# A change to a kernel

A Trainium2 kernel in raw Bass. Each change is traced through the code before it is run; then its result is given, and at the end why.

## The inputs

From the reference program:

~~~python
D_MODEL = 1024
BATCH = 1
SEQ = 1024
DEPTH = 1
CHUNK = 64
Q_BLOCK = 128
PLE_DIM = 256
D_FF = 4 * D_MODEL
EPS = 1e-6
GLA_HEADS = 4
GLA_DK = D_MODEL // 16
GLA_DV = D_MODEL // 8
GLA_GATE_RANK = 16
GLA_TAU = 16.0
GLA_WIDTH = GLA_HEADS * GLA_DV
MLA_HEADS = 8
MLA_NOPE = 64
MLA_ROPE = 32
MLA_V = 64
MLA_QK = MLA_NOPE + MLA_ROPE
MLA_Q_RANK = 256
MLA_KV_RANK = 128
MLA_WIDTH = MLA_HEADS * MLA_V
ROPE_THETA = 10000.0
D_MIX = GLA_WIDTH + MLA_WIDTH
IN_SPLITS = (GLA_HEADS * GLA_DK, GLA_HEADS * GLA_DK, GLA_WIDTH, GLA_GATE_RANK,
             GLA_WIDTH, MLA_Q_RANK, MLA_KV_RANK, MLA_ROPE)
D_IN = (GLA_HEADS * GLA_DK * 2 + GLA_WIDTH * 2 + GLA_GATE_RANK
        + MLA_Q_RANK + MLA_KV_RANK + MLA_ROPE)
CTX_LEN = 256
GRID_W = 64
N_MIXERS = 3
N_ATTN = (DEPTH + 2) // N_MIXERS
N_FNET = (DEPTH + 1) // N_MIXERS
N_RWKV = DEPTH // N_MIXERS
NORM_EPS = 1e-6
DA_HEADS = 8
DA_HEAD_DIM = D_MODEL // DA_HEADS // 2
ROPE_BASE = 10000.0
SUBLN_EPS = 1e-5
FN_GROUPS = 8
def setup_inputs(seed=0):
    out = dict(first_inputs(seed))
    for name, value in second_inputs(seed + 1).items():
        if name != "x":
            out[name + "_2"] = value
    return out
def setup_inputs(seed=0):
    import zlib
    import numpy as np
    out = dict(_drawn_inputs(seed))
    spreads = {}
    factors = {'gla_gate_b': 3.049,
     'mla_q_norm': 7.237,
     'mla_kv_norm': 3.843,
     'qk_norm_q': 6.832,
     'qk_norm_k': 6.745,
     'ple_norm': 4.795,
     'b_ple_gate': 4.874,
     'ctx_2': 8.0,
     'c_ctx_2': 7.507,
     'norm_gain_2': 8.0,
     'ada_b_2': 8.0,
     'final_gain_2': 7.722,
     'da_lam_q_2': 8.0,
     'da_lam_k_2': 8.0,
     'da_subln_gain_2': 22.15}
    for name, (base, spread) in spreads.items():
        noise = np.random.default_rng([zlib.crc32(name.encode()), seed]).standard_normal(out[name].shape)
        drawn = base * np.exp(spread * noise) if base else spread * noise
        out[name] = jnp.asarray(drawn.astype(out[name].dtype))
    for name, factor in factors.items():
        out[name] = (out[name] * factor).astype(out[name].dtype)
    return out
~~~

## The kernel

This version passes the check below. Parts that the changes do not touch are left out, as marked.

~~~python
from contextlib import ExitStack
import concourse.bass as bass
from concourse import mybir
F32 = mybir.dt.float32
F32R = mybir.dt.float32r
I32 = mybir.dt.int32
ALU = mybir.AluOpType
ACT = mybir.ActivationFunctionType
AX = mybir.AxisListType
P = 128
S = 1024
D = 1024
TT = S // P
KT = D // P
# ... lines 15 to 19 left out
GH, GDK, GDV, GR = 4, 64, 128, 16
MH, MNOPE, MROPE, MV, MQK = 8, 64, 32, 64, 96
MQR, MKVR = 256, 128
DH, DD = 8, 64
# ... lines 24 to 27 left out
class Tiles:
    def __init__(self):
        self.halves = [None, None]
    def __getitem__(self, at):
        rows, k, cols = at
        half, i = divmod(k, KT // 2)
        return self.halves[half][rows, i, cols]
class Chip:
# ... lines 36 to 46 left out
    def banks(self, name, ctx, n=8):
# ... lines 48 to 52 left out
    def renew_semaphores(self):
        nc, used = self.nc, self.used
        with nc.Block() as block:
            @block.gpsimd
            def _(pool):
                numbers = sorted(s.num for s in used)
                at = 0
                for i in range(1, len(numbers) + 1):
                    if i == len(numbers) or numbers[i] != numbers[i - 1] + 1:
                        nc.gpsimd.sem_clear(range(numbers[at], numbers[i - 1] + 1))
                        at = i
# ... lines 64 to 69 left out
    c.sums = c.sb("sums", [P, TT])
# ... lines 71 to 92 left out
    per = TT // HALVES
    return [([(c.H[:, t, :], load[t * P:(t + 1) * P, :] if load is not None else None)
              for t in range(h * per, (h + 1) * per)], gain, bias, (c.Xhi, c.Xlo), h * NCOL) for h in range(HALVES)]
def norm_transpose(nc, chip, name, parts):
    c = chip
    tiles = [x for part in parts for x in part[0]]
# ... lines 99 to 101 left out
    with ExitStack() as ctx:
# ... lines 103 to 108 left out
        banks = c.banks(f"{name}_ps", ctx)
# ... lines 110 to 118 left out
        def bank_of(n):
            h, k = divmod(n, KT)
            tile_list, gain, bias, out, at = parts[h]
            width = len(tile_list) * P
            return banks[n % 8][:, 0:width], k, slice(at, at + width), gain, bias, out
# ... lines 124 to 143 left out
        def _(pool):
            for h in range(len(parts)):
                cols = slice(first[h], first[h + 1])
# ... lines 147 to 194 left out
class Weights:
# ... lines 196 to 211 left out
    def load_chunk(self, sp, n):
# ... lines 213 to 215 left out
        at = 0
        for piece in (ap if isinstance(ap, list) else [ap]):
            w = piece.shape[1]
            sp.dma_start(self.stage[:, n % SLOTS, at:at + w], piece).then_inc(self.loaded[n % SLOTS], 16)
            at += w
# ... lines 221 to 265 left out
        banks = c.banks(f"{name}_ps", ctx)
# ... lines 267 to 323 left out
def latent_prepare(nc, chip, a, d):
# ... lines 325 to 328 left out
    with ExitStack() as ctx:
# ... lines 330 to 357 left out
        banks = c.banks("mp_ps", ctx)
# ... lines 359 to 375 left out
        def _(sp):
# ... lines 377 to 379 left out
            sp.dma_start(gq[:], a["qk_norm_q"].to_broadcast([P, MQK])).then_inc(loaded, 16)
            sp.dma_start(gk[:], a["qk_norm_k"].to_broadcast([P, MQK])).then_inc(loaded, 16)
            sp.dma_start(pos_i[:], a["positions"][0].rearrange("(t p) -> p t", p=P)).then_inc(loaded, 16)
            sp.dma_start(freq[:], a["inv_freq"].to_broadcast([P, 16])).then_inc(loaded, 16)
            for n, rows in enumerate(w_rows):
                sp.dma_start(w_f[:, n, 0:rows.shape[1]], rows).then_inc(wloaded[n], 16)
            for t in range(TT):
# ... lines 387 to 389 left out
                for q in range(2):
                    sp.wait_ge(lo_ready, 4 * t + 2 * (q + 1))
                    cols = slice(t * P, (t + 1) * P)
# ... lines 393 to 399 left out
        def _(pool):
# ... lines 401 to 406 left out
            for n, rows in enumerate(w_rows):
                w = rows.shape[1]
# ... lines 409 to 421 left out
        def _(act):
# ... lines 423 to 431 left out
            for n, rows in enumerate(w_rows):
                act.wait_ge(wloaded[n], 16)
                nc.scalar.activation(w_dst[n][0], w_f[:, n, 0:rows.shape[1]], ACT.Copy).then_inc(w_hi_ready, 1)
# ... lines 435 to 479 left out
        def _(dve):
# ... lines 481 to 488 left out
            step(nc.vector.tensor_tensor(ang[:], pos[:].unsqueeze(2).to_broadcast([P, TT, 16]),
                                         freq[:].unsqueeze(1).to_broadcast([P, TT, 16]), ALU.mult))
# ... lines 491 to 542 left out
            def norm_rope(t):
# ... lines 544 to 547 left out
                for g in range(2):
                    hs = slice(4 * g, 4 * g + 4)
                    nc.vector.tensor_tensor(nrm[:, b, 0, hs], bank[g][:, 0:QW].rearrange("p (h n) -> p h n", h=4),
                                            rs[:, 0, hs].unsqueeze(2).to_broadcast([P, 4, MQK]), ALU.mult)\
                        .then_inc(dve_step, 1)
                    nc.vector.tensor_tensor(nrm[:, b, 1, hs, 0:MNOPE],
                                            bank[2 + g][:].rearrange("p (h n) -> p h n", h=4)[:, :, 0:MNOPE],
                                            rs[:, 1, hs].unsqueeze(2).to_broadcast([P, 4, MNOPE]), ALU.mult)\
                        .then_inc(dve_step, 1)
                steps[0] += 4
                step(nc.vector.tensor_tensor(nrm[:, b, 1, :, MNOPE:],
                                             zc[:, t, 400:432].unsqueeze(1).to_broadcast([P, MH, MROPE]),
                                             rs[:, 1].unsqueeze(2).to_broadcast([P, MH, MROPE]), ALU.mult))
                for q, g in ((0, gq), (1, gk)):
                    x = nrm[:, b, q]
                    step(nc.vector.tensor_tensor(x, x, g[:].unsqueeze(1).to_broadcast([P, MH, MQK]), ALU.mult))
                    x1, x2 = x[:, :, 64:80], x[:, :, 80:96]
                    cs = cos[:, t].unsqueeze(1).to_broadcast([P, MH, 16])
                    sn = sin[:, t].unsqueeze(1).to_broadcast([P, MH, 16])
# ... lines 567 to 589 left out
        def _(pe):
# ... lines 591 to 599 left out
            def up(t):
                tok = slice(t * P, (t + 1) * P)
# ... lines 602 to 629 left out
def gated_linear_attention(nc, chip, a, d):
# ... lines 631 to 633 left out
    UNITS = [(h, p) for h in range(TT // CH) for p in range(GH // 2)]
# ... lines 635 to 638 left out
    BLOCKS = ([(0, 0, P, 0, P)] + [(1, at, 64, 0, 64) for at in range(0, P, 64)] +
              [(NQ - 1, at, 32, 0, 32) for at in range(0, P, 32)] + [(2, at, 16, 16, 16) for at in range(0, P, 32)])
    with ExitStack() as ctx:
# ... lines 642 to 651 left out
        causal = sb("causal", [P, P])
# ... lines 653 to 661 left out
        st = sb("st", [P, 4, P])
# ... lines 663 to 665 left out
        on = sb("on", [P, 2, CH, 2 * GDV])
        banks = c.banks("gla_ps", ctx)
# ... lines 668 to 684 left out
        scored, st_ready, st_used = sem("scored"), sem("st_ready"), sem("st_used")
# ... lines 686 to 692 left out
        def _(sp):
            first, second = slice(0, UT), slice(UT, S)
            for place, src, s in (
# ... lines 696 to 699 left out
                (causal[:], a["gla_causal"], mask_loaded),
                (v, d["gv"].rearrange("t p n -> p t n"), v_loaded),
                (gain[:], a["gla_out_norm"].to_broadcast([P, GDV]), gate_loaded),
# ... lines 703 to 712 left out
            for m in range(PIECES):
                g, half = divmod(m, 2)
                cols = slice(g * NCOL, (g + 1) * NCOL)
# ... lines 716 to 719 left out
                if half == 0:
                    if g >= 2:
                        store_row(g - 2)
                    sp.dma_start(ada_b[:, g % 2], a["ada_b_2"][:, cols].to_broadcast([2, NCOL]))\
# ... lines 724 to 729 left out
        def _(pool):
# ... lines 731 to 738 left out
            def prep(u, part):
# ... lines 740 to 742 left out
                if u >= 2 and part == 1:
                    pool.wait_ge(st_used, 2 * CH * (u - 1))
# ... lines 745 to 757 left out
            for n in range(CHUNKS):
                u, i = divmod(n, CH)
                if n < TT:
                    g = gate[:, n].rearrange("p (h n) -> p h n", h=GH)
                    nc.gpsimd.tensor_tensor(g, g, gain[:].unsqueeze(1).to_broadcast([P, GH, GDV]), ALU.mult)\
# ... lines 763 to 767 left out
        def _(act):
# ... lines 769 to 817 left out
                nc.scalar.activation(kdt[:, n % 2], banks[5][:, 0:P], ACT.Copy).then_inc(kdt_ready, 1)
            def square(n):
                act.wait_ge(st_used, 2 * (n + 1))
                if n:
                    act.wait_ge(o_summed, n)
                nc.scalar.activation(o_sq[:], banks[3 + n % 2][:, 0:2 * GDV], ACT.Square).then_inc(o_squared, 1)
            def out(u):
                h, p = UNITS[u]
                for i in range(2):
                    act.wait_ge(turned, 2 * u + i + 1)
                    nc.scalar.activation(c.Xhi[:, 2 * p + i, h * UT:(h + 1) * UT], banks[0][:], ACT.Copy)\
                        .then_inc(hi_ready, 1)
            for i in range(CH):
                prep(0, i)
            act.wait_ge(cond_loaded, 32)
            nc.scalar.activation(cond[:], cond_in[:], ACT.Silu).then_inc(cond_ready, 1)
            keys(0)
            for n in range(CHUNKS):
                u, i = divmod(n, CH)
                if u + 1 < len(UNITS):
                    prep(u + 1, i)
                if n + 1 < CHUNKS:
                    keys(n + 1)
                square(n)
                if i == 1 and u:
                    out(u - 1)
            out(len(UNITS) - 1)
        @block.vector
        def _(dve):
            steps = [0]
            def step(ins):
                steps[0] += 1
                ins.then_inc(dve_step, 1)
                dve.wait_ge(dve_step, steps[0])
            dve.wait_ge(loaded, 16 * 3)
            dve.wait_ge(ready0, 2)
            def difference(slot, block_len, ref, sign=1):
                bb = b[:].rearrange("p (n t) -> p n t", t=block_len)
                rr = bb[:, :, ref:ref + 1].to_broadcast([P, UT // block_len, block_len])
                o = diff[:, slot].rearrange("p (n t) -> p n t", t=block_len)
                return nc.vector.tensor_tensor(o, bb, rr, ALU.subtract) if sign > 0 else \
                    nc.vector.tensor_tensor(o, rr, bb, ALU.subtract)
            def prep(u, part):
                h, p = UNITS[u]
                qq = qT[:, p, h * UT:(h + 1) * UT]
                par = u % 2
                dve.wait_ge(qk_loaded[h], 32)
                def decayed(i, need, src):
                    dve.wait_ge(exp_ready, 7 * u + need)
                    nc.vector.tensor_tensor(qs[:, par, i], qq, src, ALU.mult).then_inc(q_used, 1)
                if part == 0:
                    dve.wait_ge(mag_ready, u + 1)
                    nc.vector.tensor_scalar(low[:], banks[0][:], gb[:, p:p + 1], 0.0, ALU.add, ALU.min)\
                        .then_inc(low_ready, 1)
                    dve.wait_ge(low_ready, u + 1)
                    dve.wait_ge(ln_ready, u + 1)
                    step(nc.vector.tensor_tensor(low[:], low[:], mag[:], ALU.subtract))
                    if u:
                        dve.wait_ge(exp_ready, 7 * u)
                    nc.vector.tensor_tensor_scan(b[:], reset[:], low[:], 0.0, ALU.mult, ALU.add).then_inc(b_ready, 1)
                    dve.wait_ge(b_ready, u + 1)
                    if u >= 2:
                        dve.wait_ge(st_used, 2 * CH * (u - 1))
                    difference(0, 2 * LEVELS[0], LEVELS[0] - 1).then_inc(diff_ready, 1)
                    difference(1, 2 * LEVELS[1], LEVELS[1] - 1).then_inc(diff_ready, 1)
                if part == 1:
                    decayed(0, 1, expo[:, 0])
                    difference(0, 2 * LEVELS[2], LEVELS[2] - 1).then_inc(diff_ready, 1)
                    decayed(1, 2, expo[:, 1])
                    step(difference(1, 16, 7))
                    nc.vector.tensor_scalar(diff[:, 1], diff[:, 1], 80.0 * TAU, -80.0 * TAU, ALU.min, ALU.max)\
                        .then_inc(diff_ready, 1)
                if part == 2:
                    decayed(2, 3, expo[:, 0])
                    difference(0, P, P - 1, -1).then_inc(diff_ready, 1)
                if part == 3:
                    decayed(3, 4, expo[:, 1])
                    dve.wait_ge(exp_ready, 7 * u + 6)
                    nc.vector.tensor_copy(dec[:, par], expo[:, 0].rearrange("p (c t) -> p c t", t=P)[:, :, P - 1])\
                        .then_inc(dve_step, 1)
# ... lines 898 to 910 stand in the diff
                dve.wait_ge(update_ready, n + 1)
                dve.wait_ge(st_used, 2 * (n + 1))
                for hd in range(2):
                    rows, cols = slice(64 * hd, 64 * hd + 64), slice(GDV * hd, GDV * (hd + 1))
                    last = nc.vector.scalar_tensor_tensor(
                        out=state[rows, p, cols], in0=state[rows, p, cols], scalar=dec[rows, u % 2, i:i + 1],
                        in1=banks[6][rows, cols], op0=ALU.mult, op1=ALU.add)
                last.then_inc(state_ready, 1)
                dve.wait_ge(o_squared, n + 1)
                if n:
                    dve.wait_ge(o_rstd, n)
                nc.vector.tensor_reduce(out=o_ss[:], in_=o_sq[:].rearrange("p (h n) -> p h n", h=2), op=ALU.add,
                                        axis=AX.X).then_inc(o_summed, 1)
            def finish(n):
                u, i = divmod(n, CH)
                h, p = UNITS[u]
                t = h * CH + i
                dve.wait_ge(gate_ready, t + 1)
                dve.wait_ge(o_rstd, n + 1)
                if i == 0 and u >= 2:
                    dve.wait_ge(turned, 2 * (u - 1))
                for hd in range(2):
                    cols = slice(GDV * hd, GDV * (hd + 1))
                    last = nc.vector.scalar_tensor_tensor(
                        out=on[:, u % 2, i, cols], in0=banks[3 + n % 2][:, cols], scalar=o_rs[:, n % 2, hd:hd + 1],
                        in1=gate[:, t, (2 * p + hd) * GDV:(2 * p + hd + 1) * GDV], op0=ALU.mult, op1=ALU.mult)
                last.then_inc(o_done, 1)
            def out(u):
                h, p = UNITS[u]
                for i in range(2):
                    dve.wait_ge(hi_ready, 2 * u + i + 1)
                    nc.vector.tensor_tensor(c.Xlo[:, 2 * p + i, h * UT:(h + 1) * UT], banks[0][:],
                                            c.Xhi[:, 2 * p + i, h * UT:(h + 1) * UT].bitcast(F32), ALU.subtract)\
                        .then_inc(lo_ready, 1)
            def row(g):
                dve.wait_ge(ada_w_used, 2 * (g + 1))
                dve.wait_ge(ada_b_loaded[g % 2], 16 * (g // 2 + 1))
                if g >= 2:
                    dve.wait_ge(ada_stored[g % 2], 16 * (g // 2))
                nc.vector.tensor_tensor(ada_row[:, g % 2], banks[7][0:2, :], ada_b[:, g % 2], ALU.add)\
                    .then_inc(ada_row_ready, 1)
            for i in range(CH):
                prep(0, i)
            dve.wait_ge(mask_loaded, 16)
            mask(0)
            for n in range(CHUNKS):
                u, i = divmod(n, CH)
                if n % 2 == 0 and 0 < n <= PIECES:
                    row(n // 2 - 1)
                if u + 1 < len(UNITS):
                    prep(u + 1, i)
                if n + 1 < CHUNKS:
                    mask(n + 1)
                if n:
                    finish(n - 1)
                advance(n)
                if i == 1 and u:
                    out(u - 1)
            finish(CHUNKS - 1)
            out(len(UNITS) - 1)
        @block.tensor
        def _(pe):
            pe.wait_ge(loaded, 16 * 3)
            for t in range(TT):
                last = nc.tensor.transpose(banks[t // 4][0:GR, (t % 4) * P:(t % 4 + 1) * P], glow[:, t, :], c.ident[:])
            last.then_inc(gl_turned, 1)
            pe.wait_ge(gl_ready, 2)
            pe.wait_ge(ready0, 2)
            def gates(u):
                h, p = UNITS[u]
                if u:
                    pe.wait_ge(low_ready, u)
                if u >= 3:
                    pe.wait_ge(lo_ready, 2 * (u - 2))
                nc.tensor.matmul(banks[0][:], w2[:, p * P:(p + 1) * P], glowT[:, h * UT:(h + 1) * UT],
                                 start=True, stop=True).then_inc(pre_ready, 1)
            def scores(n):
                u, i = divmod(n, CH)
                par = u % 2
                tok = slice(i * P, (i + 1) * P)
                if i == 0:
                    pe.wait_ge(q_used, 5 * (u + 1))
                    pe.wait_ge(k_used, 5 * (u + 1))
# ... lines 994 to 1010 stand in the diff
                t, par = h * CH + i, u % 2
                tok = slice(i * P, (i + 1) * P)
                vv = v[:, t, 2 * p * GDV:(2 * p + 2) * GDV]
                pe.wait_ge(kdt_ready, n + 1)
                if n:
                    pe.wait_ge(state_ready, n)
                nc.tensor.matmul(banks[6][:, 0:2 * GDV], kdt[:, n % 2], vv, start=True, stop=True)\
                    .then_inc(update_ready, 1)
                if n >= 2:
                    pe.wait_ge(o_done, n - 1)
                ob = banks[3 + n % 2]
                nc.tensor.matmul(ob[:, 0:2 * GDV], qs[:, par, NQ, tok], state[:, p], start=True, stop=True,
# ... lines 1023 to 1029 stand in the diff
                    last.then_inc(st_used, 1)
            def out(u):
                pe.wait_ge(o_done, (u + 1) * CH)
                ahead = min(u + 3, len(UNITS))
                pe.wait_ge(mag_ready, ahead)
                pe.wait_ge(low_ready, ahead)
                for hd in range(2):
                    if 2 * u + hd:
                        pe.wait_ge(lo_ready, 2 * u + hd)
                    for i in range(CH):
                        last = nc.tensor.transpose(banks[0][:, i * P:(i + 1) * P], on[:, u % 2, i, GDV * hd:GDV * (hd + 1)],
                                                   c.ident[:])
                    last.then_inc(turned, 1)
            def modulate(m):
                g, half = divmod(m, 2)
                if half == 0:
                    pe.wait_ge(cond_ready, 1)
                    if g:
                        pe.wait_ge(ada_row_ready, g)
                pe.wait_ge(ada_w_loaded[m % 4], 16 * (m // 4 + 1))
                for k in range(KT // 2):
                    last = nc.tensor.matmul(banks[7][0:2, :], cond[:, half * (KT // 2) + k, :], ada_w[:, m % 4, k],
                                            start=(half == 0 and k == 0), stop=(half == 1 and k == KT // 2 - 1))
                last.then_inc(ada_w_used, 1)
            gates(0)
            scores(0)
            pe.wait_ge(v_loaded, 16)
            for n in range(CHUNKS):
                u, i = divmod(n, CH)
                if i == 0 and u + 1 < len(UNITS):
                    gates(u + 1)
                if i == 3 or n + 1 == CHUNKS:
                    outputs(n)
                if n + 1 < CHUNKS:
                    scores(n + 1)
                if i != 3:
                    outputs(n)
                if n < PIECES:
                    modulate(n)
                if i == 1 and u:
                    out(u - 1)
            out(len(UNITS) - 1)
def latent_attention(nc, chip, a, d):
    c = chip
    HEADS_OUT = GH * GDV // P
    QT = S // P
    N = MH * QT
    first_chunk = []
    m = 0
    for n in range(N + 1):
        first_chunk.append(m)
        m += (n % QT) // 4 + 1
    with ExitStack() as ctx:
        sb = lambda n, s, dt=F32: c.sb("ma_" + n, s, dt, ctx=ctx)
        sem = lambda n: c.sem("ma_" + n, ctx)
        q_hi, q_lo = sb("q_hi", [MQK, 2, S], F32R), sb("q_lo", [MQK, 2, S], F32R)
        k_hi, k_lo = sb("k_hi", [MQK, 2, S], F32R), sb("k_lo", [MQK, 2, S], F32R)
        v = sb("v", [P, 2, TT, 2, MV], F32R)
        prob = sb("prob", [P, 3, S])
        diag = sb("diag", [P, 3, P])
        o_low = sb("o_low", [MV, NCOL])
        o_sum = sb("o_sum", [MV, NCOL])
        pT_hi, pT_lo = sb("pT_hi", [P, TT, NCOL], F32R), sb("pT_lo", [P, TT, NCOL], F32R)
        low_score, sums, inv = (sb(x, [P, 2]) for x in ("low_score", "sums", "inv"))
        mask_f = sb("mask_f", [1, 2, P])
        mask = sb("mask", [1, 2, P], F32R)
        scores = [ctx.enter_context(nc.psum_tensor(f"ma_scores{i}", [P, S], F32)) for i in range(2)]
        turn_bank = c.banks("ma_turn", ctx, 3)
        o_bank = c.banks("ma_o", ctx, 1)
        loaded = [sem(f"loaded{i}") for i in range(2)]
        mask_ready, scored, low_score_ready, exp_ready = (
            sem("mask_ready"), sem("scored"), sem("low_score_ready"), sem("exp_ready"))
        inv_ready, diag_ready, turned, hi_ready, lo_ready = (
            sem("inv_ready"), sem("diag_ready"), sem("turned"), sem("hi_ready"), sem("lo_ready"))
        x_loaded = sem("x_loaded")
        mod_scale = sb("mod_scale", [P, 2, KT])
        mod_loaded, mod_ready = sem("mod_loaded"), sem("mod_ready")
        o_ready, o_low_ready, o_sum_ready, o_hi, o_lo = (
            sem(x) for x in ("o_ready", "o_low_ready", "o_sum_ready", "o_hi", "o_lo"))
        block = ctx.enter_context(nc.Block())
        @block.sync
        def _(sp):
# ... lines 1112 to 1121 left out
            for i in range(2):
                for place, at in ((c.mod_bias[:, i], 0), (mod_scale[:, i], D)):
                    sp.dma_start(place, d["mod_row"][i, at:at + D].rearrange("(k p) -> p k", p=P)).then_inc(mod_loaded, 16)
# ... lines 1125 to 1132 left out
        def _(pe):
            pe.wait_ge(mask_ready, 4)
            def score(n):
# ... lines 1136 to 1141 left out
                q = slice(qt * P, (qt + 1) * P)
                keys = (qt + 1) * P
                for at in range(0, keys, NCOL):
                    end = min(at + NCOL, keys)
                    out = scores[n % 2][:, at:end]
                    nc.tensor.matmul(out, q_hi[:, s, q], k_hi[:, s, at:end], start=True, stop=False)
                    nc.tensor.matmul(out, q_hi[:, s, q], k_lo[:, s, at:end], start=False, stop=False)
                    last = nc.tensor.matmul(out, q_lo[:, s, q], k_hi[:, s, at:end], start=False, stop=True)
                last = nc.tensor.matmul(scores[n % 2][:, keys - P:keys], mask[:, 0], mask[:, 1], start=False,
                                        stop=True, skip_group_check=True)
                last.then_inc(scored, 1)
# ... lines 1153 to 1163 left out
            def values(m):
# ... lines 1165 to 1169 left out
                for j in range(n_k):
                    at = max(0, j - 4 * half) * P
                    both = v[:, h % 2, j].rearrange("p a v -> p (a v)")
                    nc.tensor.matmul(o_bank[0][:, at:], both, pT_hi[:, j, at:], start=(j == 0), stop=True,
                                     skip_group_check=True)
                    last = nc.tensor.matmul(o_bank[0][0:MV, at:], v[:, h % 2, j, 0], pT_lo[:, j, at:],
# ... lines 1176 to 1190 left out
        def _(act):
# ... lines 1192 to 1201 left out
            def high(n):
                qt = n % QT
                q = slice((qt % 4) * P, (qt % 4 + 1) * P)
# ... lines 1205 to 1211 left out
            def out(m):
# ... lines 1213 to 1218 left out
                rows = slice(64 * (h % 2), 64 * (h % 2) + 64)
                nc.scalar.activation(c.Xhi[rows, HEADS_OUT + h // 2, half * NCOL:(half + 1) * NCOL], o_sum[:],
# ... lines 1221 to 1231 left out
        def _(dve):
            def row_min(n):
                keys = (n % QT + 1) * P
                i = slice(n % 2, n % 2 + 1)
                dve.wait_ge(scored, n + 1)
                nc.vector.tensor_reduce(out=low_score[:, i], in_=scores[n % 2][:, 0:keys], op=ALU.min, axis=AX.X)\
                    .then_inc(low_score_ready, 1)
            def invert(n):
                i = slice(n % 2, n % 2 + 1)
# ... lines 1241 to 1244 left out
            def low(n):
                qt = n % QT
                q = slice((qt % 4) * P, (qt % 4 + 1) * P)
# ... lines 1248 to 1254 left out
            def out(m):
# ... lines 1256 to 1261 left out
                rows = slice(64 * (h % 2), 64 * (h % 2) + 64)
                cols = slice(half * NCOL, (half + 1) * NCOL)
                nc.vector.tensor_tensor(c.Xlo[rows, HEADS_OUT + h // 2, cols], o_sum[:],
                                        c.Xhi[rows, HEADS_OUT + h // 2, cols].bitcast(F32), ALU.subtract)\
# ... lines 1266 to 1284 left out
def project_into_residual(nc, chip, name, weights, gate=None):
    c = chip
    groups = [[weights[k * P:(k + 1) * P, n * NCOL:(n + 1) * NCOL] for k in range(KT)] for n in range(HALVES)]
    with ExitStack() as ctx:
# ... lines 1289 to 1297 left out
        banks = c.banks(f"{name}_ps", ctx)
# ... lines 1299 to 1319 left out
        def _(pe):
            for n, (g, t) in enumerate(outs):
                if n >= 8:
                    pe.wait_ge(added, n - 7)
                tok = slice(t * P, (t + 1) * P)
# ... lines 1325 to 1329 left out
        def _(dve):
            if gate is not None:
                dve.wait_ge(gate_loaded, 16)
            for n, (g, t) in enumerate(outs):
                cols = slice(g * NCOL, (g + 1) * NCOL)
# ... lines 1335 to 1341 left out
def mlp(nc, chip, a):
# ... lines 1343 to 1345 left out
    with ExitStack() as ctx:
# ... lines 1347 to 1361 left out
        def rows(n):
# ... lines 1363 to 1367 left out
            at = g * NCOL + j * P
            return a["w_mlp_down"][0, at:at + P, half * NCOL:(half + 1) * NCOL]
        @block.sync
        def _(sp):
            for n in range(G * 2 * KT):
                if n >= SLOTS:
                    sp.wait_ge(w_lo_ready, n - SLOTS + 1)
                sp.dma_start(stage[:, n % SLOTS], rows(n)).then_inc(loaded[n % SLOTS], 16)
# ... lines 1376 to 1418 left out
        def _(dve):
            for g in range(G):
# ... lines 1421 to 1430 left out
                for o in range(DOWN):
                    n = g * DOWN + o
                    t, half = divmod(o, HALVES)
                    cols = slice(half * NCOL, (half + 1) * NCOL)
# ... lines 1435 to 1438 left out
        def _(pe):
            for g in range(G):
# ... lines 1441 to 1450 left out
                for o in range(DOWN):
                    n = g * DOWN + o
                    t, half = divmod(o, HALVES)
                    tok = slice(t * P, (t + 1) * P)
# ... lines 1455 to 1466 left out
def ple(nc, chip, a):
# ... lines 1468 to 1471 left out
    for half in range(HALVES):
        cols = slice(half * NCOL, (half + 1) * NCOL)
        groups.append([proj[k * P:(k + 1) * P, cols] for k in range(PK)])
        groups.append([gate_w[k * P:(k + 1) * P, cols] for k in range(KT)])
    with ExitStack() as ctx:
# ... lines 1477 to 1484 left out
        banks = c.banks("ple_ps", ctx)
# ... lines 1486 to 1492 left out
        def _(sp):
            for h in range(2):
# ... lines 1495 to 1498 left out
                if h == 0:
                    sp.dma_start(bias[:], a["b_ple_gate"].to_broadcast([P, D])).then_inc(bias_loaded, 16)
# ... lines 1501 to 1505 left out
        def _(pe):
# ... lines 1507 to 1514 left out
            for half in range(HALVES):
                for t in range(TT):
                    n = half * TT + t
                    tok = slice(t * P, (t + 1) * P)
# ... lines 1519 to 1550 left out
        def _(dve):
# ... lines 1552 to 1558 left out
            for n in range(2 * TT):
                half, t = divmod(n, TT)
                cols = slice(half * NCOL, (half + 1) * NCOL)
# ... lines 1562 to 1570 left out
def differential_project(nc, chip, a, d, ctx_hi, ctx_lo):
# ... lines 1572 to 1576 left out
    tiles = {g: TT + CT if g in K_G + V_G else TT for g in range(G)}
# ... lines 1578 to 1583 left out
    with ExitStack() as ctx:
# ... lines 1585 to 1592 left out
        banks = c.banks("dp_ps", ctx, BANKS)
# ... lines 1594 to 1642 left out
        def places(n):
            g, o = outs[n]
            hs = slice(4 * (g % 2), 4 * (g % 2) + 4)
# ... lines 1646 to 1694 left out
        def _(dve):
# ... lines 1696 to 1716 left out
            for n, (g, o) in enumerate(outs):
                if n < R:
# ... lines 1719 to 1722 left out
                    if o < TT:
                        x = banks[n % BANKS][:].rearrange("p (m a b q) -> p m a b q", a=2, b=2, q=16)
                        y = dst.rearrange("p m (a b q) -> p m a b q", a=2, b=2, q=16)
                        cs, sn = (t[:, o].rearrange("p (a q) -> p a q", a=2).unsqueeze(1).to_broadcast([P, 8, 2, 16])
# ... lines 1727 to 1748 left out
def differential_attention(nc, chip, a, d):
# ... lines 1750 to 1756 left out
    PIECES = [(at, min(at + NCOL, K)) for at in range(0, K, NCOL)]
    with ExitStack() as ctx:
# ... lines 1759 to 1765 left out
        low_score, sums, inv = (sb(x, [P, 2, 2]) for x in ("low_score", "sums", "inv"))
# ... lines 1767 to 1775 left out
        scored, low_score_ready, exp_ready = sem("scored"), sem("low_score_ready"), sem("exp_ready")
# ... lines 1777 to 1783 left out
        def _(sp):
            sp.dma_start(lam_in[:, 0], a["da_lam_q_2"].to_broadcast([P, 2, DD])).then_inc(lam_loaded, 16)
            sp.dma_start(lam_in[:, 1], a["da_lam_k_2"].to_broadcast([P, 2, DD])).then_inc(lam_loaded, 16)
# ... lines 1787 to 1806 left out
        def _(pe):
            def score(n, z):
# ... lines 1809 to 1814 left out
                for at, end in PIECES:
                    for i, k in enumerate((k_hi, k_lo)):
                        last = nc.tensor.matmul(scores[z][:, at:end], q[:, s, z, qt * P:(qt + 1) * P],
                                                k[:, s, z, at:end], start=(i == 0), stop=(i == 1))
                last.then_inc(scored, 1)
# ... lines 1820 to 1856 left out
        def _(act):
# ... lines 1858 to 1866 left out
            def high(n, i):
                qs = slice((n % 4) * P, (n % 4 + 1) * P)
# ... lines 1869 to 1893 left out
        def _(pool):
            for n in range(N + 1):
                if n < N:
# ... lines 1897 to 1899 left out
                    nc.gpsimd.tensor_tensor(p1, p1, ratio[:, i].to_broadcast([P, K - SHARE]), ALU.mult)\
# ... lines 1901 to 1912 left out
        def _(dve):
# ... lines 1914 to 1922 left out
            def row_min(n, z):
                dve.wait_ge(scored, 2 * n + z + 1)
# ... lines 1925 to 1940 left out
            def low(n, i):
                qs = slice((n % 4) * P, (n % 4 + 1) * P)
# ... lines 1943 to 1963 left out
def head_norm_project(nc, chip, a, d):
# ... lines 1965 to 1974 left out
    with ExitStack() as ctx:
# ... lines 1976 to 1983 left out
        rows = sb("rows", [DH, DH, P])
# ... lines 1985 to 1987 left out
        banks = c.banks("hp_ps", ctx, BANKS)
# ... lines 1989 to 1999 left out
        def _(sp):
# ... lines 2001 to 2018 left out
            sp.dma_start(gate[:], d["mod_row"][0:1, 2 * D:3 * D].to_broadcast([P, D])).then_inc(gate_loaded, 16)
# ... lines 2020 to 2089 left out
        def _(pe):
# ... lines 2091 to 2097 left out
            def wide(n):
# ... lines 2099 to 2102 left out
                nc.tensor.matmul(wide_bank[n % 2][:], rows[:, h, :], rs[:], start=True, stop=True)\
                    .then_inc(wide_ready, 1)
            def result(n):
# ... lines 2106 to 2110 left out
                tok = slice(t * P, (t + 1) * P)
# ... lines 2112 to 2131 left out
        def _(dve):
            dve.wait_ge(gain_loaded, 16)
            nc.vector.tensor_scalar(gain[:], gain[:], 1.0 - LAMBDA_INIT, None, ALU.mult).then_inc(gain_ready, 1)
            nc.vector.tensor_copy(rows[:], c.ident[0:DH, 0:DH].unsqueeze(2).to_broadcast([DH, DH, P]))\
# ... lines 2136 to 2142 left out
            def low(n):
                half, h = divmod(n, DH)
                cols = slice(half * NCOL, (half + 1) * NCOL)
# ... lines 2146 to 2148 left out
            def add(n):
                half, g, t = outs[n]
                cols = slice(g * NCOL, (g + 1) * NCOL)
# ... lines 2152 to 2174 left out
def final_norm(nc, chip, a, out):
    c = chip
    with ExitStack() as ctx:
# ... lines 2178 to 2183 left out
        def _(pool):
            for h in range(2):
                cols = slice(4 * h, 4 * h + 4)
# ... lines 2187 to 2197 left out
        def _(sp):
            sp.dma_start(gain[:], a["final_gain_2"].rearrange("(a n) -> a n", a=1).to_broadcast([P, D]))\
# ... lines 2200 to 2204 left out
def program(nc, a, out):
    with ExitStack() as ctx:
# ... lines 2207 to 2222 left out
        with ExitStack() as x_ctx:
# ... lines 2224 to 2226 left out
            rows = [slice(k * P, (k + 1) * P) for k in range(KT)]
# ... lines 2228 to 2231 left out
            tok_place = lambda name, width: (lambda o: [(d[name][o], slice(0, width))])
            groups = [
                ([[w_in[r, g_low:g_r], w_in[r, c_q:c_q + MQR + MKVR + MROPE]] for r in rows], False,
                 tok_place("zc", 432), ACT.Copy, one),
                ([w_in[r, 0:NCOL] for r in rows], True,
                 lambda o: [(d["gqk"][o // HALVES, :, (o % HALVES) * NCOL:(o % HALVES + 1) * NCOL], slice(0, NCOL))],
                 ACT.Copy, lambda o: GDK ** -0.5 if o < TT // 2 else 1.0),
                ([w_in[r, NCOL:2 * NCOL] for r in rows], False, tok_place("gv", NCOL), ACT.Copy, one),
                ([w_in[r, g_r:c_q] for r in rows], False, tok_place("gr", NCOL), ACT.Silu, one),
# ... lines 2241 to 2291 left out
    for name, array in [(n, inputs[n]) for n in _INS] + list(shape_constants().items()):
        array = np.ascontiguousarray(array)
# ... lines 2294 to 2300 left out
~~~

## The check

Each version is built for the chip and then run in the instruction-level simulator with its race detector on. The run must end, and the outputs must be finite and agree with the reference within bounds. A version can fail by a data race, a semaphore race, a deadlock, NaN or inf, wrong values, a read of memory that it has not written, or a refusal by the build. The simulator fills memory that was never written with NaN and refuses most reads of bytes that still belong to an earlier tile.

## Change 1, to the kernel above

~~~diff
--- before.py
+++ after.py
@@ -898,13 +898,12 @@
                     steps[0] += 1
                     decayed(4, 6, expo[:, 0])
             def mask(n):
-                for hd in range(2):
-                    m = 2 * n + hd
-                    dve.wait_ge(scored, m + 1)
-                    if m >= 4:
-                        dve.wait_ge(st_used, m - 3)
-                    nc.vector.tensor_tensor(st[:, m % 4], banks[1 + m % 2][:, 0:P], causal[:], ALU.mult)\
-                        .then_inc(st_ready, 1)
+                dve.wait_ge(scored, n + 1)
+                if n >= 2:
+                    dve.wait_ge(st_used, 2 * (n - 1))
+                at = 2 * (n % 2)
+                nc.vector.tensor_tensor(st[:, at:at + 2], banks[1 + n % 2][:, 0:2 * P].rearrange("p (a b) -> p a b", b=P),
+                                        causal[:].unsqueeze(1).to_broadcast([P, 2, P]), ALU.mult).then_inc(st_ready, 1)
             def advance(n):
                 u, i = divmod(n, CH)
                 h, p = UNITS[u]
@@ -994,17 +993,16 @@
                 if n:
                     pe.wait_ge(kdt_ready, n)
                 nc.tensor.transpose(banks[5][:, 0:P], ks[:, par, NQ, tok], c.ident[:]).then_inc(kd_turned, 1)
+                if n >= 2:
+                    pe.wait_ge(st_ready, n - 1)
                 for hd in range(2):
-                    m = 2 * n + hd
                     rows = slice(64 * hd, 64 * hd + 64)
-                    if m >= 2:
-                        pe.wait_ge(st_ready, m - 1)
                     for lv, at, n_s, ahead, n_t in BLOCKS:
                         at_s, at_t = i * P + at, i * P + at + ahead
-                        last = nc.tensor.matmul(banks[1 + m % 2][at:at + n_s, at + ahead:at + ahead + n_t],
+                        last = nc.tensor.matmul(banks[1 + n % 2][at:at + n_s, hd * P + at + ahead:hd * P + at + ahead + n_t],
                                                 ks[rows, par, lv, at_s:at_s + n_s], qs[rows, par, lv, at_t:at_t + n_t],
                                                 start=True, stop=True, skip_group_check=True)
-                    last.then_inc(scored, 1)
+                last.then_inc(scored, 1)
             def outputs(n):
                 u, i = divmod(n, CH)
                 h, p = UNITS[u]
@@ -1023,7 +1021,7 @@
                                  skip_group_check=True)
                 for hd in range(2):
                     m = 2 * n + hd
-                    pe.wait_ge(st_ready, m + 1)
+                    pe.wait_ge(st_ready, n + 1)
                     last = nc.tensor.matmul(ob[:, GDV * hd:GDV * (hd + 1)], st[:, m % 4],
                                             vv[:, GDV * hd:GDV * (hd + 1)], start=False, stop=True,
                                             skip_group_check=True)
~~~

### Trace

1. The diff, hunk by hunk.
 - `mask(n)`: two vector instructions per n become one. It reads `banks[1 + n % 2][:, 0:2 * P]` as [P, 2, P] and `causal` broadcast to [P, 2, P], and writes `st[:, at:at + 2]` with `at = 2 * (n % 2)`. It waits `scored` n+1 and `st_used` 2(n−1), and increments `st_ready` once.
 - `scores(n)`: one wait on `st_ready` n−1 from n = 2. Both heads go to bank 1 + n%2, head hd at columns hd·128. `scored` rises once, after both heads.
 - `outputs(n)`: the wait becomes `st_ready` n+1. The operand `st[:, m % 4]` stays.

2. Shapes and operands of the new mask. `st` is `sb("st", [P, 4, P])`, so `at:at + 2` is 0:2 for even n and 2:4 for odd n, inside the four slots. The bank slice holds 256 fp32, 1 KiB of a 2 KiB bank, split as a=2, b=128. `causal` is [P, P]; `unsqueeze(1).to_broadcast([P, 2, P])` gives the same shape. One input is in PSUM and one in SBUF, within the Trainium skill's PSUM rule of at most one PSUM tensor input per VectorE instruction. All start at partition 0 and the output is fp32 in SBUF. The operand is legal.

3. Does the slot order match the readers? In `outputs`, m = 2n + hd and slot m % 4. For n = 0: slots 0, 1, against at = 0. For n = 1: slots 2, 3, against at = 2. For n = 5: m = 10, 11 gives slots 2, 3, against at = 2. Column block a = hd of the bank goes to slot at + hd, and `scores` puts head hd at columns hd·128. The heads reach the right matmuls.

4. Is every byte the mask reads written? The first entry of `BLOCKS` is (0, 0, P, 0, P). Its output is rows 0:128, columns hd·128 to hd·128 + 128. Both heads together fill 0:256. The later entries overwrite parts: (1, at, 64, 0, 64) the diagonal 64 squares, then the 32 squares, then 16 rows at columns at+16. For at = 96, hd = 1 the last one covers 128 + 112 to 128 + 128 = 256. Nothing leaves the range.

5. Do the two heads' flags disturb each other, now that they share a bank? Every matmul in `scores` has `start=True, stop=True`. By the Trainium skill's PSUM page a first matmul clears bits over the bank and its quadrants but not data, then overwrites its own elements. Head 1 clearing head 0's bits matters only if head 0 accumulates later, and no matmul into these banks has `start=False`. Head 0's data stays.

6. Semaphore counts on `scored`. Each `scores(n)` adds one, on the last matmul of head 1. `mask(n)` waits n+1: for n = 0 it is 1, for n = 1 it is 2. The skill's TensorE page states that matmuls complete in program order, so the last one covers all 22 of n. No printed line besides `mask` waits on `scored` of this block; lines 769 to 817 and 731 to 757 are not all shown.

7. Reuse of the bank. `scores(2)` waits `st_ready` 1, so `mask(0)`, the last reader of bank 1, is complete. `scores(3)` waits 2, so `mask(1)` has left bank 2. In general n waits n−1, meaning masks 0 to n−2. While `mask(n − 1)` reads the other bank, PE writes this one, so VectorE and PE never meet in one bank. `scores(0)` and `scores(1)` have no such wait; bank 1 was earlier written by the glow transposes `banks[t // 4]`, and `pe.wait_ge(gl_ready, 2)` stands before `scores(0)`; its incrementing lines are left out and unchanged.

8. Reuse of `st`. `mask(2)` writes slots 0, 1 after `st_used` 2, both increments of `outputs(0)`. `mask(3)` waits 4, through `outputs(1)`. `mask(n)` waits for outputs 0 to n−2, exactly the last readers of its slots. `outputs(n)` waits `st_ready` n+1 in both trips of hd, which means mask n is complete. The second wait is redundant.

9. Can the waits lock? PE at n = 0: `scores(1)` has no new wait, then `outputs(0)` needs `st_ready` 1 from `mask(0)`, issued before the vector loop. At n = 1: `scores(2)` needs 1, `outputs(1)` needs 2; the vector engine issued `mask(1)` in trip 0 with no `st_used` wait. In trip 1 `mask(2)` needs `st_used` 2, from `outputs(0)`, which precedes `scores(2)` on PE, and `scored` 3. At n = 3 (i = 3): `outputs(3)` comes first and needs `st_ready` 4; `mask(3)` belongs to vector trip 2 and needs `st_used` 4 and `scored` 4, both from earlier PE work. `scores(4)` then needs 3. The last trip runs `outputs` alone, needing the last mask from the trip before. Every wait points backwards.

10. `prep` guards. `st_used` still rises by two per n, so `2 * CH * (u - 1)` keeps its meaning. `outputs(n)` follows mask n, which follows all scores of n, so `ks` and `qs` are still free when the guard opens.

11. Two row tiles in one bank. Head 0 takes operand rows 0:64 and head 1 rows 64:128. Before, `1 + m % 2` gave each head its own bank; now both write bank 1 + n%2 with no wait between. The skill's PSUM page warns that TensorE writes from different row tiles of one tiling mode into one bank and quadrant collide when simultaneous. At the join, head 0 ends with (2, 96, 16, 16, 16), a narrow 32-column tile, and head 1 begins with (0, 0, P, 0, P), a full-width one. These are different column modes, so the measured case is not the adjacent pair; head 0's own full-width matmul lies eleven matmuls earlier. The columns written are disjoint, so no byte is shared. The skill does not say what a change of mode does at this join. The question stays open as a possible bank conflict.

12. Weighing. Counts, slots, coverage, flags and liveness agree. The riskiest new access is head 1's first matmul into the bank head 0 has just written. Byte overlap is excluded by `hd * P + at + ahead`, and order of completion by the PE queue; only the row-tile conflict remains, as a possible B. The forecast is a pass with that reserve.

Verdict before the run: it passes the check (chance of passing: 60 in 100).

### Result

The version failed with a data race.

~~~text
PsumBankConflict: PSUM bank conflict (core 0): PE WRITE(gla_ps1) and the earlier PE WRITE(gla_ps1) both use PSUM bank 1, partitions 0-31, and nothing orders them: the earlier instruction is PE instruction #1139 and engine PE is only synchronized with PE instructions through #1137. PSUM collision: two Tensor Engine matmuls from different row tiles (stationary operands at SBUF partitions 0 and 64, tiling mode 64x128) write the same PSUM bank quadrant (partitions 0-127 and 0-127) without ordering. The PE array runs different row tiles of one tiling mode concurrently; on trn2 this is NRT error 1004 (PSUM_COLLISION) at 4 or more fp32 columns per matmul and silently wrong sums at 1-2 columns.
Prior Instruction I-3516 :  PE Matmult out=[dt.float32@gla_ps1_set:[[512, 128], [1, 128]]] in=[dt.float32@gla_qs_set:[[5120, 64], [1, 128]], dt.float32@gla_ks_set:[[5120, 64], [1, 128]]] start_tensor_calc=True stop_tensor_calc=True tile_size=(64, 128) tile_position=(0, 0) 
Current Instruction I-3527 :  PE Matmult out=[dt.float32@gla_ps1_set+128:[[512, 128], [1, 128]]] in=[dt.float32@gla_qs_set+327680:[[5120, 64], [1, 128]], dt.float32@gla_ks_set+327680:[[5120, 64], [1, 128]]] start_tensor_calc=True stop_tensor_calc=True tile_size=(64, 128) tile_position=(64, 0) 
~~~

## Trying a fix

Step 11 names this conflict but wrongly discounts it as non-adjacent. In bank 1, #1139 (I-3516) is head 0's full-width matmul, tile position (0, 0). I-3527 is head 1's, at (64, 0), and PE is synchronized only through #1137. Head 1 needs a wait covering head 0's matmuls.

~~~diff
--- before.py
+++ after.py
@@ -899,5 +899,5 @@
                     decayed(4, 6, expo[:, 0])
             def mask(n):
-                dve.wait_ge(scored, n + 1)
+                dve.wait_ge(scored, 2 * (n + 1))
                 if n >= 2:
                     dve.wait_ge(st_used, 2 * (n - 1))
@@ -998,4 +998,6 @@
                 for hd in range(2):
                     rows = slice(64 * hd, 64 * hd + 64)
+                    if hd:
+                        pe.wait_ge(scored, 2 * n + 1)
                     for lv, at, n_s, ahead, n_t in BLOCKS:
                         at_s, at_t = i * P + at, i * P + at + ahead
@@ -1003,5 +1005,5 @@
                                                 ks[rows, par, lv, at_s:at_s + n_s], qs[rows, par, lv, at_t:at_t + n_t],
                                                 start=True, stop=True, skip_group_check=True)
-                last.then_inc(scored, 1)
+                    last.then_inc(scored, 1)
             def outputs(n):
                 u, i = divmod(n, CH)
~~~

Head 0's last matmul brings `scored` to 2n+1, and head 1 waits for that count, so the two row tiles are ordered in each bank. The combined mask waits for 2(n+1), after both heads. The new PE wait depends only on earlier PE work and cannot lock. Reuse by `scores(n + 2)` stays ordered through `mask(n)`. The remaining risk is a left-out use of `st_ready`, whose count still differs from the original; that seems unlikely. Chance of passing: 90 in 100.

The patched version passed the check.

The run confirms the cause; the patched version was not run on a chip. The patch cures the fault: head 1's writes wait for head 0's completion, while the one mask instruction and one `st_ready` increment per n remain. Given up are the single `scored` increment and any overlap of the two heads' score matmuls. "Head 1 needs a wait" is too narrow: separate banks also protect, as before the change. The doubt about left-out `st_ready` uses was a guess. No other printed place shows the slip.

## Why change 1 failed

The deciding rule, from the Trainium skill's PSUM page, goes by bank and quadrant: software must order writes of different row tiles of one tiling mode there, so disjoint columns do not help. Before the change `banks[1 + m % 2]` protected these lines, since m = 2n + hd makes m % 2 equal hd. On a chip such writes raise error 1004 when simultaneous; whether this pair, with ten matmuls of other tile shapes between, would coincide is not run.

The trace in hindsight. Step 11 found the shared bank and the warning, then discounted them: "so the measured case is not the adjacent pair". It weighed only the neighbouring matmuls at the join, as if those in between could order the two full-width blocks. No printed line makes them do so.

The code shows the pair before the run: both heads walk the same `BLOCKS` list with `rows` starting at 0 and 64, so every entry has a same-mode partner in one bank, and no wait stands inside the loops. The patched version puts one there.

Step 12 kept the row-tile conflict as a reserve, yet forecast a pass, citing "order of completion by the PE queue". In-order completion does not exclude overlap in time. The count in step 6 holds: 11 blocks per head, 22 per n.

To carry over. When a change packs matmul outputs into fewer PSUM banks, list the row tile of each writer, and where different row tiles of one tiling mode would write one bank and quadrant, use separate banks or a real wait. Disjoint columns, PE queue order, or matmuls of another tile shape in between do not count as ordering for this checker.
